# A change to a kernel

A Trainium2 kernel in Tile. Each change is traced through the code before it is run; then its result is given, and at the end why.

## The inputs

From the reference program:

~~~python
D_MODEL = 1024
BATCH = 1
SEQ = 1024
DEPTH = 1
GRID_W = 64
CTX_LEN = 256
HG_HEADS = 4
HG_DK = 128
HG_DV = 128
HG_KEY = HG_HEADS * HG_DK
HG_VAL = HG_HEADS * HG_DV
HG_CHUNK = 64
ATT_HEADS = 8
ATT_KV_HEADS = 2
ATT_HEAD_DIM = 64
ATT_GROUPS = ATT_HEADS // ATT_KV_HEADS
ATT_Q = ATT_HEADS * ATT_HEAD_DIM
ATT_KV = ATT_KV_HEADS * ATT_HEAD_DIM
Q_BLOCK = 128
ROPE_AXIS_DIM = ATT_HEAD_DIM // 2
ROPE_THETA = 10000.0
N_EXPERTS = 16
EC_CAPACITY_FACTOR = 2
EXPERT_FF = 1024
IN_SPLITS = (HG_KEY, HG_KEY, HG_KEY, HG_VAL, HG_VAL, ATT_Q, ATT_KV, ATT_KV, D_MODEL, D_MODEL)
IN_COLS = 3 * HG_KEY + 2 * HG_VAL + ATT_Q + 2 * ATT_KV + 2 * D_MODEL
N_MOD = 6
NORM_EPS = 1e-6
kernel_name = "hybrid_hgrn2_gqa_ec_moe_diffusion_layer"
_drawn_inputs = setup_inputs
def setup_inputs(seed: int = 0) -> dict:
    key = jax.random.key(seed)
    ks = jax.random.split(key, 24)
    n = jax.random.normal
    f32 = jnp.float32
    d = D_MODEL
    return {
        "x": n(ks[0], (BATCH, SEQ, d), f32),
        "c": n(ks[1], (BATCH, d), f32),
        "ctx": n(ks[2], (BATCH, CTX_LEN, d), f32),
        "c_ctx": n(ks[3], (d,), f32),
        "w_mod": n(ks[4], (DEPTH, d, N_MOD * d), f32) * (0.5 * d ** -0.5),
        "b_mod": n(ks[5], (DEPTH, N_MOD * d), f32) * 0.02,
        "norm1_g": 1.0 + 0.1 * n(ks[6], (DEPTH, d), f32),
        "norm2_g": 1.0 + 0.1 * n(ks[7], (DEPTH, d), f32),
        "w_in": n(ks[8], (DEPTH, d, IN_COLS), f32) * d ** -0.5,
        "hg_lb_logits": 0.5 * n(ks[9], (2, DEPTH + 1, HG_KEY), f32),
        "hg_norm_g": 1.0 + 0.1 * n(ks[10], (DEPTH, HG_VAL), f32),
        "q_norm_g": 1.0 + 0.1 * n(ks[11], (DEPTH, ATT_HEAD_DIM), f32),
        "k_norm_g": 1.0 + 0.1 * n(ks[12], (DEPTH, ATT_HEAD_DIM), f32),
        "w_branch_a": n(ks[13], (DEPTH, HG_VAL, d), f32) * HG_VAL ** -0.5,
        "w_branch_b": n(ks[14], (DEPTH, ATT_Q, d), f32) * ATT_Q ** -0.5,
        "w_out": n(ks[15], (DEPTH, d, d), f32) * d ** -0.5,
        "w_router": n(ks[16], (DEPTH, d, N_EXPERTS), f32) * d ** -0.5,
        "w_exp_gate": n(ks[17], (DEPTH, N_EXPERTS, d, EXPERT_FF), f32) * d ** -0.5,
        "w_exp_up": n(ks[18], (DEPTH, N_EXPERTS, d, EXPERT_FF), f32) * d ** -0.5,
        "w_exp_down": n(ks[19], (DEPTH, N_EXPERTS, EXPERT_FF, d), f32) * EXPERT_FF ** -0.5,
        "final_norm_g": 1.0 + 0.1 * n(ks[20], (d,), f32),
    }
def setup_inputs(seed=0):
    import zlib
    import numpy as np
    out = dict(_drawn_inputs(seed))
    spreads = {}
    factors = {'ctx': 8.0,
     'c_ctx': 5.05,
     'b_mod': 4.09,
     'norm2_g': 3.033,
     'hg_norm_g': 4.665,
     'q_norm_g': 8.0,
     'k_norm_g': 8.0}
    for name, (base, spread) in spreads.items():
        noise = np.random.default_rng([zlib.crc32(name.encode()), seed]).standard_normal(out[name].shape)
        drawn = base * np.exp(spread * noise) if base else spread * noise
        out[name] = __import__('jax').numpy.asarray(drawn.astype(out[name].dtype))
    for name, factor in factors.items():
        out[name] = (out[name] * factor).astype(out[name].dtype)
    return out
~~~

## The kernel

This version passes the check below. Parts that the changes do not touch are left out, as marked.

~~~python
from contextlib import ExitStack
import numpy as np
from collections import deque
import concourse.bass as bass
import concourse.tile as tile
from concourse import mybir
F32 = mybir.dt.float32
F32R = mybir.dt.float32r
BF = mybir.dt.bfloat16
I32 = mybir.dt.int32
U8 = mybir.dt.uint8
U16 = mybir.dt.uint16
AF = mybir.ActivationFunctionType
OP = mybir.AluOpType
AX = mybir.AxisListType
PSUM = bass.MemoryType.PSUM
DRAM = bass.MemoryType.DRAM
D = 1024
T = 1024
CT = 256
TT = T + CT
EPS = 1e-6
def view(t, off, dims):
    a = t if isinstance(t, bass.AP) else t[:]
# ... lines 25 to 42 stand in the diff
            if "space" not in kw:
                kw["side"] = side
        return tc.tile_pool(**kw)
    consts = top.enter_context(mkpool(name="consts", bufs=1))
    spill = top.enter_context(mkpool(name="spill", bufs=1, space=DRAM))
    rt = top.enter_context(mkpool(name="rt", bufs=1))
    wp = top.enter_context(mkpool(name="wp", bufs=1))
    wpx = top.enter_context(ExitStack())
    nw = [0]
    sgx = wpx.enter_context(ExitStack())
    stg = sgx.enter_context(mkpool(name="stg", bufs=3))
    SH = [0]
    def staged(emit_to, n, dst, p, eng=None):
        x = stg.tile([128, 512], F32, name="stg", tag="stg")
        with tc.high_priority(offset=SH[0]):
            (eng or nc.scalar.copy)(x[:, :n], p)
        nc.sync.dma_start(dst, x[:, :n])
    ident = consts.tile([128, 128], F32, name="ident")
    nc.sync.dma_start(ident, A["c_ident"])
# ... lines 62 to 121 left out
    def wload(src, kt, ncols, rowlen, off, hl=None):
        raw = wp.tile([128, 2048], F32, name="raw", tag="raw", bufs=1)
        if not hl:
            hl = [wp.tile([128, 2048], F32R, name="w" + x, tag="w%s%d" % (x, nw[0] % 2)) for x in ("hi", "lo")]
            nw[0] += 1
        hi, lo = hl
# ... lines 128 to 143 left out
    ws.specs = [[(A["w_in"], 8, 256, W_IN, c)] for c in order]
    ws.specs += [[(A[n], 4, 512, 1024, c * 512)] for n in ("w_branch_a", "w_branch_b") for c in range(2)]
    ws.specs += [[(A["w_out"], 8, 256, 1024, c * 256)] for c in range(2)]
    hxp = top.enter_context(ExitStack())
    hx_pool = hxp.enter_context(mkpool(name="hx", bufs=1))
    HX = [[hx_pool.tile([128, 8, 512], F32R, name="hx", tag=f"hx0{i}") for i in range(2)]]
    hcp = top.enter_context(ExitStack())
# ... lines 151 to 154 left out
    pp2x = top.enter_context(ExitStack())
# ... lines 156 to 191 left out
    with ExitStack() as st:
# ... lines 193 to 195 left out
        nc.sync.dma_start(cc[:8], A["c"].rearrange("a (k p) -> (a k) p", p=128))
        nc.sync.dma_start(cc[8:], A["c_ctx"].rearrange("(k p) -> k p", p=128))
        X = {}
        def xload(t):
            X[t] = pool.tile([128, D], F32, name="xt", tag="xt", bufs=4)
            nc.sync.dma_start(X[t], A["ctx"][0, t * 128:(t + 1) * 128] if t < 2 else A["x"][0, (t - 2) * 128:(t - 1) * 128])
# ... lines 202 to 204 left out
        for k in range(8):
            w = wp.tile([128, 2048], F32, name="wm", tag=("whi0", "wlo0", "whi1", "wlo1")[k % 4])
            nc.sync.dma_start(w, dram(A["w_mod"], k * 128 * 6144, [[6144, 128], [1, 2048]]))
# ... lines 208 to 212 left out
        nc.scalar.dma_start(n1, A["norm1_g"].rearrange("a (k p) -> (a k) p", p=128))
        bm = pool.tile([16, 128], F32, name="bm")
        nc.scalar.dma_start(bm, A["b_mod"][0, :2048].rearrange("(k p) -> k p", p=128))
        mf = pool.tile([128, 7, 128], F32, name="mf", tag="xnc")
        nc.gpsimd.dma_start(mf, A["c_masks"])
# ... lines 218 to 285 left out
                                       op0=OP.add, op1=OP.mult)
        def modulate(xt, dst, o, n, j):
            for k in range(8):
                (nc.gpsimd if k in MP else nc.vector).tensor_scalar(xt[:, k], xt[:, k], sv[:, k, j:j + 1], modc[:, k, j:j + 1], op0=OP.mult, op1=OP.add)
                split(dst[0][:, k, o:o + n], dst[1][:, k, o:o + n], xt[:, k])
        modulate(xnc, HC, 0, CT, 1)
        for t in range(10):
            if XB[t] > 7:
                normalise(t)
        for t in range(6):
            if XC[t] > 7:
                turn_in(t)
        (w,), ahead = ws.next()
        dense(natural(*w, to_v(0), range(2)))
        modulate(halves[0], HX[0], 0, 512, 0)
        for t in range(2, 6):
            if t - 2 < XD:
                dense(natural(*w, to_v(0), [t]))
            turn_in(t + 4)
# ... lines 305 to 312 stand in the diff
            eng.tensor_tensor(u(o, i), u(x, 1 - i), u(s, i), op=OP.mult)
    def gain_rows(rows, n):
        nc.scalar.dma_start(rows[:, 0], dram(A[n], 0, [[0, 128], [1, 64]]))
        for a in range(2):
            for f in range(2):
                nc.scalar.dma_start(rows[:, 1, a * 32 + f * 16:a * 32 + f * 16 + 16],
                                    dram(A[n], a * 32 + 16 - f * 16, [[0, 128], [1, 16]]))
    LK, KQ = -150, 2
    lbp = consts.tile([128, 2, 4], F32, name="lbp")
    lb1 = consts.tile([128, 2, 4], F32, name="lb1")
    with ExitStack() as st:
        pool = st.enter_context(mkpool("right", name="sa", bufs=2))
        pps = st.enter_context(mkpool(name="saps", bufs=1, space=PSUM))
        lg = pool.tile([16, 128], F32, name="lg", bufs=1)
        nc.scalar.dma_start(lg, A["hg_lb_logits"].rearrange("a l (h p) -> (a l h) p", p=128))
        pl = pps.tile([128, 16], F32, name="pl")
        (w,), ahead = ws.next()
        ahead()
        dense(natural(*w, to_v(1), range(10)))
# ... lines 332 to 346 left out
        for i, n in enumerate(("c_cos", "c_sin")):
            a = pool.tile([128, 8, 64], F32, name="rot", bufs=1, tag="rot%d" % i)
            nc.scalar.dma_start(a, A[n].rearrange("(t p) c -> p t c", p=128))
# ... lines 350 to 358 left out
        with tc.high_priority(offset=LK):
# ... lines 360 to 375 left out
        def keys_turn():
            for g in range(2):
                for t0 in range(0, 10, 4):
                    n = min(4, 10 - t0)
                    kd = [pool.tile([128, 4, 2, 64], F32R, name="kd", tag="kd%d" % i)[:, :n] for i in range(2)]
                    with tc.high_priority(offset=LK):
# ... lines 382 to 401 left out
        for hp in range(2):
            for d in range(2):
# ... lines 404 to 410 left out
                for k in range(4 * hp + 2 * d, 4 * hp + 2 * d + 2):
                    for j in range(2):
                        wm = pool.tile([128, 2048], F32, name="wm", tag="wm")
                        nc.sync.dma_start(wm, dram(A["w_mod"], k * 128 * 6144 + 2048 + j * 2048, [[6144, 128], [1, 2048]]))
# ... lines 415 to 419 left out
        sQ = spill.tile([4, 128, T], F32, name="sQ")
        def to_q(h):
            def emit(g, n, p):
                staged(None, n, sQ[h, :, g - CT:g - CT + n], p)
            return emit
        def q_proj(hp):
            (w,), ahead = ws.next()
            ahead()
            for m in range(2):
                yield from transposed(*w, m, to_q(hp * 2 + m), False)
        dense(q_proj(0))
        sel = pool.tile([128, 8, 8], F32, name="sel", bufs=1)
        nc.gpsimd.memset(sel, 0.0)
        nc.gpsimd.memset(view(sel, 0, [[9, 8]]), 1.0)
        br = pool.tile([8, 512], F32, name="br", bufs=1)
        nc.scalar.dma_start(br, A["b_mod"][0, 2048:].rearrange("(j c) -> j c", c=512))
        pr = pps.tile([8, 512], F32, name="pr")
        for j in range(8):
            nc.tensor.matmul(pr, sel[:, j], acc[:, j * 512:(j + 1) * 512], start=(j == 0), stop=(j == 7))
# ... lines 439 to 446 stand in the diff
    sAQ = spill.tile([8, 128, 512], F32, name="sAQ")
    FL = 2.9
    kvx = top.enter_context(ExitStack())
    kvp = kvx.enter_context(mkpool("right", name="kv", bufs=1))
    with ExitStack() as st:
        pool = st.enter_context(mkpool("right", name="hg", bufs=1))
        ps = st.enter_context(mkpool(name="hgps", bufs=3, space=PSUM))
        hgn = pool.tile([128, 512], F32, name="hgn")
        nc.sync.dma_start(hgn, dram(A["hg_norm_g"], 0, [[0, 128], [1, 512]]))
        def g_proj(hp):
            def emit(t, p):
                s = stg.tile([128, 512], F32, name="stg", tag="stg")[:, :256]
                nc.scalar.activation(s, p, AF.Sigmoid)
                nc.vector.tensor_tensor(s, s, p, op=OP.mult)
                nc.gpsimd.tensor_tensor(s, s, hgn[:, hp * 256:hp * 256 + 256], op=OP.mult)
                c = t - 2
                for m in range(2):
                    nc.sync.dma_start(sG[hp * 2 + m, c // 4, :, c % 4], s[:, m * 128:m * 128 + 128])
            (w,), ahead = ws.next()
# ... lines 466 to 539 left out
        def states(h, K, Z, acc, tt):
# ... lines 541 to 574 left out
                last = (d, i0, cs, kt)
            fill.run(0.8)
            advance(*last)
            fill.run(2.5)
            outs = []
            for g in range(2):
                gs = pool.tile([128, 4, 128], F32, name="gl", tag="gl", bufs=2)
                nc.sync.dma_start(gs, sG[h, g])
                p = ps.tile([128, 4, 128], F32, name="po", tag="po")
                for j in range(4):
                    c = 4 * g + j
                    cs = slice(c * 128, (c + 1) * 128)
                    nc.tensor.matmul(p[:, j], acc[:, c], V[:, 2 + c], start=True, stop=False)
                    nc.tensor.matmul(p[:, j], Z[:, 1, cs], S[:, 0, c], start=False, stop=False)
                    nc.tensor.matmul(p[:, j], Z[:, 0, cs], S[:, 1, c], start=False, stop=True)
                sq = pool.tile([128, 4, 128], F32, name="sq", tag="sq")
                nc.scalar.activation(sq, p, AF.Square)
                ss = pool.tile([128, 4], F32, name="hss", bufs=2)
                nc.vector.tensor_reduce(ss, sq, axis=AX.X, op=OP.add)
# ... lines 594 to 600 stand in the diff
                pt = ps.tile([128, 4, 128], F32, name="pot", tag="psc")
                for j in range(4):
                    nc.tensor.transpose(pt[:, j], gs[:, j], ident)
                staged(None, 512, sOH[h, :, g * 512:(g + 1) * 512], pt.rearrange("p a b -> p (a b)"))
        for h in range(4):
            if h == 2:
                fill.until("q1")
            a = levels(h)
            fill.until("g%d" % (h // 2))
            states(h, *a)
# ... lines 611 to 626 stand in the diff
        KT = []
        for g in range(2):
            KT.append(kvp.tile([128, 2, TT], F32R, name="kT", tag="K", bufs=2))
            nc.gpsimd.dma_start(KT[g], sKT[g])
        VS = kvp.tile([128, 2, 10, 128], F32R, name="vs", tag="F")
        pool = st.enter_context(mkpool("right", name="at", bufs=1))
        for t0 in range(0, 10, 4):
            n = min(4, 10 - t0)
            x = pool.tile([128, 4, 128], F32, name="av", tag="pT0", bufs=3)[:, :n]
            nc.sync.dma_start(x, sAV[t0:t0 + n].rearrange("t p c -> p t c"))
            for g in range(2):
                split(VS[:, g, t0:t0 + n, :64], VS[:, g, t0:t0 + n, 64:], x[:, :, g * 64:g * 64 + 64])
        rows = pool.tile([128, 4, 64], F32, name="rows", tag="on")
        gain_rows(rows, "q_norm_g")
        cq = pool.tile([128, 8, 64], F32, name="cq")
        sq = pool.tile([128, 8, 64], F32, name="sq")
        for i, (n, a) in enumerate((("c_cos", cq), ("c_sin", sq))):
            nc.scalar.dma_start(a, A[n].rearrange("(t p) c -> p t c", p=128))
            (nc.gpsimd, nc.vector)[i].tensor_tensor(a, a, rows[:, i:i + 1].to_broadcast([128, 8, 64]), op=OP.mult)
# ... lines 646 to 674 left out
        PT, SU = {}, {}
        SEG = ((0, 512, 5), (512, 512, 6), (1024, 256, 7))
        def softmax(t, g, h):
# ... lines 678 to 683 left out
            for a, (c0, n, _) in enumerate(SEG):
# ... lines 685 to 687 left out
                with tc.high_priority(offset=HP):
                    nc.vector.tensor_reduce(m[:, a:a + 1], s, axis=AX.X, op=OP.max)
                ss.append(s)
            hp = tc.high_priority(offset=HP)
            hp.__enter__()
            nc.vector.tensor_scalar(m[:, 4:7], m[:, :3], nsc, None, op0=OP.mult, op1=OP.min, accum_out=m[:, 7:8])
            for a, (c0, n, bufs) in enumerate(SEG):
                p = pool.tile([128, n], F32, name="p", tag="p%d" % a, bufs=bufs)
                nc.scalar.activation(p, ss[a], AF.Exp, bias=m[:, 7:8], scale=sc, accum_out=SU[t, g][:, a, h:h + 1])
                PT[t, g, h, a] = p
            hp.__exit__(None, None, None)
        HL, PV = {}, {}
        def turn(t, g, j):
            p = ps.tile([128, 4, 128], F32, name="ptp", tag="pt", bufs=NPT)
            for h in range(4):
                nc.tensor.transpose(p[:, h], PT[t, g, h, j // 4][:, (j % 4) * 128:(j % 4 + 1) * 128], ident)
            hl = [pool.tile([128, 512], F32R, name="pT", tag="pT%d" % i, bufs=3) for i in range(2)]
            split(hl[0], hl[1], p.rearrange("p a b -> p (a b)"))
            HL[t, g, j] = hl
        def values(t, g, j):
            if j == 0:
                PV[t, g] = ps.tile([128, 4, 128], F32, name="pv", tag="pv")
            hl = HL.pop((t, g, j))
            for i in range(2):
                nc.tensor.matmul(PV[t, g].rearrange("p a b -> p (a b)"), VS[:, g, j], hl[i],
                                 start=(j == 0 and i == 0), stop=(j == 9 and i == 1))
            if j == 9:
                o = pool.tile([128, 4, 128], F32, name="ov", tag="qb")
                nc.scalar.copy(o, PV[t, g])
                PV[t, g] = o
        def back(t, g):
            o = PV.pop((t, g))
            p = ps.tile([128, 4, 128], F32, name="pto", tag="pt", bufs=NPT)
            for h in range(4):
                nc.tensor.transpose(p[:, h], o[:, h], ident)
            rs = pool.tile([128, 4], F32, name="rs", tag="rs", bufs=2)
            nc.vector.tensor_reduce(rs, SU[t, g].rearrange("p a h -> p h a"), axis=AX.X, op=OP.add)
            nc.vector.reciprocal(rs, rs)
            on = pool.tile([128, 4, 64], F32, name="on", tag="on")
# ... lines 727 to 733 stand in the diff
            p = ps.tile([128, 4, 128], F32, name="pto", tag="pt", bufs=NPT)
            for h in range(2):
                nc.tensor.transpose(p[:, h], on[:, 2 * h:2 * h + 2].rearrange("p a d -> p (a d)"), ident)
            if BR:
                d = [BR[i][:, 2 * g:2 * g + 2, t * 128:(t + 1) * 128] for i in range(2)]
                split(d[0], d[1], p[:, :2])
                return
            direct[0] = t, g
            ot = stg.tile([128, 512], F32, name="stg", tag="stg")[:, :256]
            nc.scalar.copy(ot, p[:, :2].rearrange("p a b -> p (a b)"))
            nc.sync.dma_start(sOA[2 * g:2 * g + 2, :, t * 128:(t + 1) * 128].rearrange("k p c -> p k c"),
                              ot.rearrange("p (k c) -> p k c", k=2))
        def branch_in():
            for n in range(2):
                BA.append(hx_pool.tile([128, 2, 4, 512], F32R, name="ba", tag="hx0%d" % n))
                for k in range(4):
                    x = stg.tile([128, 512], F32, name="stg", tag="stg")
                    nc.sync.dma_start(x, sOH[k, :, n * 512:n * 512 + 512])
                    with tc.high_priority(offset=LB):
                        split(BA[n][:, 0, k], BA[n][:, 1, k], x)
                    yield
        def spilled_in():
            t, g = direct[0]
            for k in range(4):
                e = 128 * (t + (k < 2 or g == 1))
                for o in range(0, e, 512):
# ... lines 760 to 762 left out
                    with tc.high_priority(offset=LB):
# ... lines 764 to 787 left out
        for n, (t, g) in enumerate(seq):
# ... lines 789 to 791 left out
            for i in range(20 + LAG - 1):
# ... lines 793 to 796 left out
                if "ge70" in fill.done:
# ... lines 798 to 800 left out
                    if opened % BP == 0 and comes and next(comes[0], 1):
# ... lines 802 to 805 left out
                    softmax(*nxt, SI.index(i))
                fill.run(FB if BR else FA)
                if i % 2 and i >= LAG:
                    values(t, g, (i - LAG) // 2)
                if n and i == BK:
                    back(*seq[n - 1])
                if n and i == OK:
                    out_turn(*seq[n - 1])
                if g == 0 and t < 7 and i == QI:
                    q_turn(t + 1)
        for x in comes:
            for _ in x:
                pass
        pj.extend([lambda: ps.tile([128, 512], F32, name="pj", tag="s", bufs=NS)] * 2)
        fill.run(1.0)
        back(7, 1)
        fill.run(2.0)
        out_turn(7, 1)
        fill.until("ba")
# ... lines 825 to 832 stand in the diff
    mpx = []
    with ExitStack() as st:
        mpx.append(epx.enter_context(mkpool("right", name="mp", bufs=1)))
        mp = mpx[0]
        epa = epx.enter_context(mkpool("right", name="epa", bufs=1))
        ps = st.enter_context(mkpool(name="mgps", bufs=2, space=PSUM))
        wr = consts.tile([128, 8, 16], F32, name="wr", tag="masks")
        nc.sync.dma_start(wr, A["w_router"][0].rearrange("(k p) e -> p k e", p=128))
        hd = consts.tile([24, 128], F32, name="hd", tag="identr")
        nc.sync.dma_start(hd[:8], dram(A["norm2_g"], 0, [[128, 8], [1, 128]]))
        nc.sync.dma_start(hd[8:], dram(sMod, 1024, [[128, 16], [1, 128]]))
        cols = rt.tile([128, 24], F32, name="cols")
        c0 = rt.tile([128, 16], F32, name="c0")
        def head():
            pv = ps.tile([128, 512], F32, name="pvc", tag="pth")
            nc.tensor.transpose(pv[:, :24], hd, ident[:24, :24])
            nc.vector.tensor_copy(cols, pv[:, :24])
            nc.vector.scalar_tensor_tensor(cols[:, 16:], cols[:, 16:], 1.0, cols[:, :8], op0=OP.add, op1=OP.mult)
        def head2():
            pc = ps.tile([128, 512], F32, name="pc0", tag="pth")
            for k in range(8):
                nc.tensor.matmul(pc[:, :16], cols[:, 8 + k:9 + k].to_broadcast([128, 128]), wr[:, k], start=(k == 0), stop=(k == 7))
            nc.vector.tensor_copy(c0, pc[:, :16])
            nc.vector.tensor_tensor(wr, wr, cols[:, 16:, None].to_broadcast([128, 8, 16]), op=OP.mult)
        MG = [[[mp.tile([128, 4, 512], F32R, name="mg", tag="mg%d%d%d" % (i, c, n)) for n in range(2)] for c in range(2)] for i in range(2)]
        WO = {}
        WO[2] = [epa.tile([128, 2048], F32R, name="wo2", tag="eraw%d" % i) for i in range(2)]
# ... lines 860 to 866 stand in the diff
                    sgm = pool.tile([128, 512], F32, name="sgm", tag="sgm%d" % b, bufs=3)
                    nc.sync.dma_start(sgm, sGT[b, 4 * c + m, :, n * 512:n * 512 + 512])
                    nc.scalar.activation(sgm, sgm, AF.Sigmoid)
                    SG[c, m, n].append(sgm)
                x = stg.tile([128, 512], F32, name="ba", tag="stg")
                nc.sync.dma_start(x, sBA[4 * c + m, :, n * 512:n * 512 + 512])
                nc.gpsimd.tensor_tensor(x, x, SG[c, m, n][0], op=OP.mult)
                SG[c, m, n][0] = x
            for i in range(GA):
                gates(*steps[i])
            for i, (c, m, n) in enumerate(steps):
                if m == 0 and n == 0:
                    (w,), ahead = ws.next()
                    ahead()
                if i + GA < len(steps):
                    gates(*steps[i + GA])
                if i == HI:
                    head()
                if i == HI + 1:
                    head2()
                if i == 4:
                    WO[2] = wload(A["w_out"], 8, 256, 1024, 512, WO[2])
                ts = slice(n * 512, n * 512 + 512)
                mo = slice(m * 128, m * 128 + 128)
                o = SG.pop((c, m, n))
# ... lines 892 to 903 left out
        nc.scalar.dma_start(offs, A["c_offs"])
        iota = epc.tile([128, 129], F32, name="iota")
        nc.scalar.dma_start(iota, A["c_iota"])
        pcol = epc.tile([128, 1], F32, name="pcol")
        nc.scalar.dma_start(pcol, A["c_iota"][0:1, :128].rearrange("a p -> p a"))
# ... lines 909 to 922 left out
        WO[3] = wload(A["w_out"], 8, 256, 1024, 768, [pool.tile([128, 2048], F32R, name="wo3%d" % i) for i in range(2)])
# ... lines 924 to 928 left out
        nc.sync.dma_start(n2, dram(A["norm2_g"], 0, [[0, 128], [1, D]]))
        nc.vector.scalar_tensor_tensor(row["s2"], row["s2"], 1.0, n2, op0=OP.add, op1=OP.mult)
        mats = pool.tile([128, 2, 128], F32, name="mats", tag="h", bufs=1)
        nc.scalar.dma_start(mats, A["c_mats"])
# ... lines 933 to 935 left out
        def y_mm(t, c, k0=0, k1=8):
            ts = slice(t % 4 * 128, t % 4 * 128 + 128)
            if (t, c) not in PY:
                if c % 2 == 0 or (t, c) == (7, 3):
                    p = ps.tile([128, 512], F32, name="py", tag="pb%d" % (c == 2 or (c == 1)))
# ... lines 941 to 946 left out
        def y_part(t, c, nc_):
            ts, cs = slice(t * 128, (t + 1) * 128), slice(c * 256, (c + nc_) * 256)
            if c == 0:
                x = pool.tile([128, D], F32, name="xin", tag="xin", bufs=2)
                nc.sync.dma_start(x, A["x"][0, ts])
                x1 = pool.tile([128, D], F32, name="x1", tag="x1", bufs=3)
                ss = pool.tile([128, 4], F32, name="ss2", bufs=2)
                hT = pool.tile([128, 8, 128], F32, name="hT", tag="hT", bufs=1)
                X1[t] = [x, x1, ss, hT]
# ... lines 956 to 973 left out
        def x1_turn(t, c, nc_):
            _, x1, _, hT, *_ = X1[t]
# ... lines 976 to 978 left out
            (nc.vector.tensor_copy if c == 2 else nc.scalar.copy)(hT[:, 2 * c:2 * c + 2 * nc_], p)
        def router(t):
            _, _, _, hT, r = X1.pop(t)
            p = ps.tile([128, 512], F32, name="plg", tag="pth")[:, :16]
            for k in range(8):
                nc.tensor.matmul(p, hT[:, k], wr[:, k], start=(k == 0), stop=(k == 7))
            m = pool.tile([128, 4], F32, name="rm", tag="rm", bufs=2)
            e = pool.tile([128, 16], F32, name="re", tag="re", bufs=2)
            with tc.high_priority(offset=100):
# ... lines 988 to 993 left out
        def spread(t):
            ab = pool.tile([128, 16, 8], F32, name="affb", tag="affb")
            with tc.high_priority(offset=100):
# ... lines 997 to 1014 left out
                    y_part(t, 0, 2)
                    turns.append(lambda: x1_turn(t, 0, 2))
                if c > 1:
                    y_part(t, c, 1)
                    turns.append(lambda: x1_turn(t, c, 1))
            if c == 3:
                turns.append(lambda: router(t))
                turns.extend([lambda: None] * NN + [lambda: spread(t)])
        for c in (1, 3):
            for t in range(2):
                y_mm(t, c)
                after(t, c)
        for t in range(2, 8):
            for c in range(4):
                y_mm(t, c)
                for _ in range(TN[t]):
                    if turns:
                        turns.popleft()()
                after(t, c)
# ... lines 1034 to 1046 stand in the diff
    slots = [(epe, "early%d" % i) for i in range(EE)] + [(wp, "raw")] + mgs[0]
    slots += [(epa, "eraw%d" % i) for i in range(2)] + mgs[1] + [(wp, "w%s%d" % (x, i)) for i in range(2) for x in ("hi", "lo")]
    slots += [(epb, "eraw%d" % i) for i in range(RB)]
    CAP = 128
    pos = rt.tile([128, 16, 8], BF, name="pos")
    aux = rt.tile([128, 8, 16, 5], BF, name="aux")
    with ExitStack() as st:
        pool = st.enter_context(mkpool(name="tk", bufs=1))
        ps = st.enter_context(mkpool(name="tkps", bufs=1, space=PSUM))
        w3 = pool.tile([128, 8, 16], F32, name="w3")
        nc.gpsimd.tensor_copy(aux[:, :, :, 0], iota[:, :8, None].to_broadcast([128, 8, 16]))
        nc.gpsimd.tensor_copy(aux[:, :, :, 1], pcol[:, :, None].to_broadcast([128, 8, 16]))
        nc.gpsimd.tensor_copy(aux[:, :, :, 2], aff)
        nc.gpsimd.tensor_tensor(w3, aff, aux[:, :, :, 2], op=OP.subtract)
        nc.gpsimd.tensor_copy(aux[:, :, :, 3], w3)
        nc.gpsimd.tensor_tensor(aux[:, :, :, 4], w3, aux[:, :, :, 3], op=OP.subtract)
        base = None
        cand = of16[:, 0:1]
        for i in range(10):
            sh = 27 - 3 * i
# ... lines 1067 to 1112 left out
        base = basei
        pt = ps.tile([128, 128], F32, name="ptr")
        nc.tensor.transpose(pt, base.bitcast(F32).to_broadcast([128, 128]), ident)
        thr = pool.tile([128, 16], F32, name="thr")
        nc.vector.tensor_copy(thr, view(pt, 0, [[8, 16]]))
        tb = thr[:, None, :].to_broadcast([128, 8, 16])
        ge = pool.tile([128, 8, 2, 16], BF, name="ge")
        nc.vector.tensor_tensor(ge[:, :, 0], aff, tb, op=OP.is_gt)
        nc.vector.tensor_tensor(ge[:, :, 1], aff, tb, op=OP.is_equal)
        gt8 = pool.tile([128, 16], BF, name="gt8")
        with nc.allow_low_precision("counts up to 8"):
            nc.vector.tensor_reduce(gt8, ge[:, :, 0].rearrange("p t e -> p e t"), axis=AX.X, op=OP.add)
        pp2 = ps.tile([128, 8, 2, 16], F32, name="pp2")
        nc.tensor.matmul(pp2.rearrange("p a b c -> p (a b c)"), tri, ge.rearrange("p a b c -> p (a b c)"), start=True, stop=False)
        for j in range(7):
            nc.tensor.matmul(pp2[:, j + 1:].rearrange("p a b c -> p a (b c)"), onesb,
                             ge[:, j:j + 1].rearrange("p a b c -> p a (b c)").to_broadcast([128, 7 - j, 32]),
                             start=False, stop=False)
        nc.tensor.matmul(pp2[:, :, 1], onesb, gt8[:, None, :].to_broadcast([128, 8, 16]), start=False, stop=True)
# ... lines 1132 to 1140 stand in the diff
        g2 = epc.tile([128, D], F32, name="g2", tag="ar")
        GI, ohs = {}, [None]
        spare = [slots.pop()]
        eh = st.enter_context(mkpool(name="eh", bufs=1))
        def route(e):
            oh = epc.tile([128, 128, 8], BF, name="oh", tag="ar16")
            nc.vector.tensor_tensor(oh, iob, pos[:, e:e + 1].to_broadcast([128, 128, 8]), op=OP.is_equal)
            ohs[0] = oh
            p = ps.tile([128, 4, 128], F32, name="px", tag="pt")
            for t in range(8):
                nc.tensor.matmul(p[:, 0, :5], oh[:, :, t], aux[:, t, e], start=(t == 0), stop=(t == 7))
            idx = ep.tile([128, 1], I32, name="idx", tag="idx", bufs=3)
            ax = ep.tile([128, 8], F32, name="ax", tag="ax", bufs=3)
            nc.vector.tensor_scalar(idx, p[:, 0, 0:1], 128.0, p[:, 0, 1:2], op0=OP.mult, op1=OP.add)
            nc.vector.tensor_copy(ax[:, :5], p[:, 0, :5])
            nc.vector.scalar_tensor_tensor(ax[:, 6:7], ax[:, 0:1], 128.0, ax[:, 1:2], op0=OP.mult, op1=OP.add)
            gt = ep.tile([128, 1], F32, name="gt", tag="gt", bufs=3)
            nc.vector.tensor_tensor(ax[:, 5:6], ax[:, 2:3], ax[:, 3:4], op=OP.add)
            nc.vector.tensor_tensor(gt, ax[:, 5:6], ax[:, 4:5], op=OP.add)
            xe = ep.tile([128, D], F32, name="xe", tag="xe", bufs=1)
            nc.gpsimd.indirect_dma_start(out=xe, out_offset=None, in_=H,
                                         in_offset=bass.IndirectOffsetOnAxis(ap=idx[:, :1], axis=0))
            GI[e] = (idx, gt, xe, ax)
        XT = {}
        def enter(e, g):
            if g == 0:
                XT[e] = [ep.tile([128, 8, 128], F32R, name="xeT", tag="xeT%d" % i) for i in range(2)]
            hl, xe = XT[e], GI[e][2]
# ... lines 1169 to 1171 left out
            with tc.high_priority(offset=HE):
                split(hl[0][:, 4 * g:4 * g + 4], hl[1][:, 4 * g:4 * g + 4], p, XL)
# ... lines 1174 to 1189 left out
        def mmx(p, x, w, kh, hooks={}):
            for k, _ in enumerate(mm3g(p, (lambda k: x[0][:, 4 * kh + k], lambda k: x[1][:, 4 * kh + k]),
                                       (lambda k: w[0][:, k], lambda k: w[1][:, k]), 4, first=(kh == 0), last=(kh == 1))):
                if k in hooks:
                    hooks[k]()
        def hid_turn(hT, hd, n):
            if n == 0:
                h = ep.tile([128, 2, 8, 128], F32R, name="hdT", tag="hdT")
                hT[:] = [h[:, 0], h[:, 1]]
# ... lines 1199 to 1201 left out
            with tc.high_priority(offset=HE):
                split(hT[0][:, 4 * n:4 * n + 4], hT[1][:, 4 * n:4 * n + 4], p, HL)
        with tc.high_priority(offset=1000):
            route(0)
            if WM:
                pw = ps.tile([128, 512], F32, name="pw", tag="py")
# ... lines 1208 to 1212 left out
        for e in range(16):
            idx, gt, _, ax = GI.pop(e)
            x = XT.pop(e)
            hT, hds = [], []
            for n in range(2):
                pgu = []
                for i, nm in enumerate(("w_exp_gate", "w_exp_up")):
                    p = ps.tile([128, 512], F32, name="pgu", tag="pgu%d" % i)
                    for kh in range(2):
                        mmx(p, x, chunk(A[nm], e, n, kh), kh)
                        if n == 1 and i == 0 and kh == 0:
                            hid_turn(hT, hds[0], 0)
# ... lines 1225 to 1228 left out
                with tc.high_priority(offset=HE):
# ... lines 1230 to 1232 left out
            py = [ps.tile([128, 512], F32, name="pye", tag="py") for n in range(2)]
            hooks = {HK[0]: lambda: hid_turn(hT, hds[1], 1)}
            if e < 15:
                hooks.update({HK[1 + g]: lambda g=g: enter(e + 1, g) for g in range(2)})
            if e < 15:
                for kh in range(2):
                    for n in range(2):
                        o = 4 * (2 * kh + n)
                        mmx(py[n], hT, chunk(A["w_exp_down"], e, n, kh), kh, {k - o: f for k, f in hooks.items()})
                ye = eh.tile([128, D], F32, name="ye", tag="ye")
                for n in range(2):
                    cs = slice(n * 512, n * 512 + 512)
                    with tc.high_priority(offset=HE):
                        nc.vector.scalar_tensor_tensor(ye[:, cs], py[n], gt, g2[:, cs], op0=OP.mult, op1=OP.mult)
                nc.gpsimd.indirect_dma_start(out=ACC, out_offset=bass.IndirectOffsetOnAxis(ap=idx[:, :1], axis=0),
                                             in_=ye, in_offset=None, compute_op=OP.add)
                continue
            tm = ep.tile([128, 8], F32, name="tm")
            nc.vector.tensor_scalar(tm, iota[:, :8], -128.0, ax[:, 6:7], op0=OP.mult, op1=OP.add)
            oh = ep.tile([128, 8, 128], F32R, name="ohl", tag="xe")
            nc.vector.tensor_tensor(oh, iota[:, None, :128].to_broadcast([128, 8, 128]),
                                    tm[:, :, None].to_broadcast([128, 8, 128]), op=OP.is_equal)
            wd = [[chunk(A["w_exp_down"], e, n, kh) for kh in range(2)] for n in range(2)]
            X2, SS = {}, {}
            q, tag = slots.pop(0)
            fg = q.tile([128, 2, D], F32, name="fg", tag=tag)[:, 0]
            nc.sync.dma_start(fg, dram(A["final_norm_g"], 0, [[0, 128], [1, D]]))
            for t in range(0, 8, 2):
                q, tag = slots.pop(0)
                x2 = q.tile([128, 2, D], F32, name="x2", tag=tag)
# ... lines 1263 to 1272 stand in the diff
                YL[n] = hl
            def last_add(t, n):
                cs = slice(n * 512, n * 512 + 512)
                p = ps.tile([128, 512], F32, name="pl", tag="pgu%d" % (t % 2))
                for i in range(2):
# ... lines 1278 to 1284 stand in the diff
                if n == 0 and t in PF:
                    nc.gpsimd.tensor_tensor(X2[t][:, cs], X2[t][:, cs], fg[:, cs], op=OP.mult)
# ... lines 1287 to 1297 stand in the diff
                        nc.gpsimd.tensor_scalar(ss[:, 2:3], ss[:, :1], ss[:, 1:2], EPS, op0=OP.add, op1=OP.add)
                        nc.gpsimd.tensor_tensor(ss[:, 3:4], ss[:, 2:3], mhalf[:, :1], op=OP.pow)
                if t >= LT:
                    u = t - LT
                    if u in PF:
                        nc.scalar.activation(X2[u][:, :512], X2[u][:, :512], AF.Copy, scale=SS[u][:, 3:4])
                        nc.vector.scalar_tensor_tensor(X2[u][:, 512:], X2[u][:, 512:], SS[u][:, 3:4], fg[:, 512:], op0=OP.mult, op1=OP.mult)
                    else:
                        nc.vector.scalar_tensor_tensor(X2[u], X2[u], SS[u][:, 3:4], fg, op0=OP.mult, op1=OP.mult)
                    nc.sync.dma_start(out[0, u * 128:(u + 1) * 128], X2[u])
    epx.close()
def consts_np():
    t = np.arange(128)
    masks = np.zeros((128, 7, 128), np.float32)
    for l in range(7):
        h = 1 << l
        masks[:, l] = (t[:, None] // (2 * h) == t[None] // (2 * h)) & (t[:, None] // h != t[None] // h)
    inv = 10000.0 ** (-np.arange(0, 32, 2, dtype=np.float32) / np.float32(32))
    tk = np.arange(T)
    ang = np.stack([(tk // 64)[:, None] * inv, (tk % 64)[:, None] * inv], 1).astype(np.float32)
# ... lines 1318 to 1327 left out
def kernel(**inputs):
# ... lines 1329 to 1331 left out
    arrays, A = {}, {}
    host = {n: np.ascontiguousarray(inputs[n]) for n in _INS}
    host.update(consts_np())
    for n, a in host.items():
        arrays["in_" + n] = a
        A[n] = nc.dram_tensor("in_" + n, a.shape, mybir.dt.from_np(a.dtype), kind="ExternalInput").ap()
    out = nc.dram_tensor("out_0", (1, T, D), F32, kind="ExternalOutput").ap()
    with tile.TileContext(nc) as tc:
        layer(tc, A, out)
    r = run_bass_kernel_spmd(nc, [arrays], core_ids=[0])
    return r.results[0]["out_0"]
~~~

## The check

Each version is built for the chip and then run in the instruction-level simulator with its race detector on. The run must end, and the outputs must be finite and agree with the reference within bounds. A version can fail by a data race, a semaphore race, a deadlock, NaN or inf, wrong values, a read of memory that it has not written, or a refusal by the build. The simulator fills memory that was never written with NaN and refuses most reads of bytes that still belong to an earlier tile. Tile gives a tile its slot at its first write; tiles of one tag take their slots in the order in which the code first writes them, while other ready work may be reordered; a deadlock over slots is found when the kernel is built. The race detector takes semaphore waits and drains, with what follows from them, as order. Queue order serves between TensorE's matmuls and transposes, except in the row-tile case below; on another engine it does not order a compute instruction's write after an earlier compute instruction's read, whatever the distance. It also counts as data races, when nothing orders them, two engines on one PSUM bank and 32-partition quadrant, reads included; two matmuls from different row tiles of one tiling mode into one bank and quadrant; and two Pool instructions in which different Q7 cores both read or both write the same 16 partitions, the cores being counted from each operand's start partition. A wait on an engine's compute instruction covers its earlier compute instructions. Most reads of SBUF or PSUM bytes last written under another tensor's name are refused, padding included.

## Change 1, to the kernel above

~~~diff
--- before.py
+++ after.py
@@ -25,18 +25,12 @@
     return bass.AP(tensor=a.tensor, offset=a.offset + off, ap=[list(a.ap[0])] + [list(d) for d in dims])
 def dram(a, off, dims):
     return bass.AP(tensor=a.tensor, offset=a.offset + off, ap=[list(d) for d in dims])
-def layer(tc, A, out, dbg=None, stop=99):
+def layer(tc, A, out):
     nc = tc.nc
     with ExitStack() as top:
         top.enter_context(tc.manual_schedule(engines={mybir.EngineType.PE}))
-        _layer(tc, nc, top, A, out, dbg or {}, stop)
-def _layer(tc, nc, top, A, out, dbg, stop):
-    def dump(name, ap):
-        if name in dbg:
-            nc.sync.dma_start(dbg[name], ap)
-    def dumps(name, idx, ap):
-        if name in dbg:
-            nc.sync.dma_start(dbg[name][idx], ap)
+        _layer(tc, nc, top, A, out)
+def _layer(tc, nc, top, A, out):
     def mkpool(side="left", **kw):
         if kw.get("space") != DRAM:
             kw["reuse_waits"] = "tile"
@@ -305,8 +299,6 @@
         modulate(halves[1], HX[1], 0, 512, 0)
         ahead()
         dense(natural(*w, to_v(0), range(2 + XD, 10)))
-    if stop <= 1:
-        return
     def rope_swap(o, x, s, eng):
         for i in range(2):
             u = lambda a, j: a.rearrange("p h (a f) -> p h a f", a=2)[:, :, :, j * 16:j * 16 + 16]
@@ -439,8 +431,6 @@
         nc.vector.tensor_tensor(br, pr, br, op=OP.add)
         nc.sync.dma_start(sMod[0].rearrange("(j c) -> j c", c=512), br)
     hcp.close()
-    if stop <= 2:
-        return
     sOH = spill.tile([4, 128, T], F32, name="sOH")
     sG = spill.tile([4, 2, 128, 4, 128], F32, name="sG")
     sGT = spill.tile([2, 8, 128, T], F32, name="sGT")
@@ -594,7 +584,6 @@
                 r = rsqrt(pool, ss, 4, 1.0 / 128, "hr")
                 for j in range(4):
                     nc.vector.scalar_tensor_tensor(gs[:, j], p[:, j], r[:, j:j + 1], gs[:, j], op0=OP.mult, op1=OP.mult)
-                dumps("ohn", (h, g), gs)
                 outs.append(gs)
                 fill.run(2.5)
             for g, gs in enumerate(outs):
@@ -611,16 +600,14 @@
         fill.until("aq1")
     pp2x.close()
     pj.pop()
-    if stop <= 3:
-        return
     sOA = spill.tile([4, 128, T], F32, name="sOA")
     sBA = spill.tile([8, 128, T], F32, name="sBA")
     BA, BR, direct = [], [], [None]
-    FA, FB = 0.26, 0.28
+    FA, FB = 0.26, 0.27
     QV, F0, F1, SI = (0, 1), 16, 3.4, (1, 6, 11, 16)
     HI, SP_, BK, OK, PA, QI = 2, 600, 2, 10, 1, 14
     HP, LAG, LB = 300, 5, -100
-    BP = 6
+    BP = 8
     NS, NPT = 3, 3
     with ExitStack() as st:
         ps = st.enter_context(mkpool(name="atps", bufs=1, space=PSUM))
@@ -727,7 +714,6 @@
             nc.scalar.copy(on, p[:, :, 64:])
             nc.vector.tensor_tensor(on, on, p[:, :, :64], op=OP.add)
             nc.vector.tensor_tensor(on, on, rs[:, :, None].to_broadcast([128, 4, 64]), op=OP.mult)
-            dumps("oa", (t, g), on)
             PV[t, g] = on
         def out_turn(t, g):
             on = PV.pop((t, g))
@@ -825,8 +811,6 @@
         fill.pause, SH[0] = 0, 0
         del pj[1:]
     kvx.close()
-    if stop <= 4:
-        return
     H = spill.tile([T, D], F32, name="H")
     ACC = spill.tile([T, D], F32, name="ACC")
     epx = top.enter_context(ExitStack())
@@ -860,7 +844,7 @@
         with ExitStack() as st2:
             pool = st2.enter_context(mkpool("right", name="sg", bufs=1))
             steps = [(c, m, n) for c in range(2) for m in range(4) for n in range(2)]
-            SG, GA = {}, 3
+            SG, GA = {}, 2
             def gates(c, m, n):
                 SG[c, m, n] = []
                 for b in range(2):
@@ -1034,13 +1018,12 @@
         while turns:
             turns.popleft()()
     wpx.close()
-    if stop <= 5:
-        return
     EE, RB, RH = 2, 1, 3
     HL, XL = None, None
     HE, SP, WM = 200, 2, 11
     HK = (3, 9, 12)
-    LT, PF, PT, PN, HN = 2, range(7), 8, 0, 200
+    LA = (2, 4, 4, 4, 1)
+    LT, PF = 2, range(7)
     nchunk, was = [0], []
     epb = epx.enter_context(mkpool("right", name="epb", bufs=1))
     mgs = [[(mpx[0], "mg%d%d%d" % (i, c, n)) for c in range(2) for i in range(2)] for n in range(2)]
@@ -1132,9 +1115,6 @@
         w = pool.tile([128, 8, 2, 16], F32, name="w")
         nc.vector.tensor_tensor(w, pp2, ge, op=OP.mult)
         nc.vector.tensor_tensor(pos.rearrange("p e t -> p t e"), w[:, :, 0], w[:, :, 1], op=OP.add)
-        dump("pos", pos)
-    if stop <= 6:
-        return
     with ExitStack() as st:
         ep = st.enter_context(mkpool(name="ep", bufs=1))
         ps = st.enter_context(mkpool(name="eps", bufs=2, space=PSUM))
@@ -1263,10 +1243,11 @@
                 nc.sync.dma_start(x2, ACC[t * 128:t * 128 + 256].rearrange("(a p) c -> p a c", p=128))
                 X2[t], X2[t + 1] = x2[:, 0], x2[:, 1]
             YL = {}
+            ylp = [ep.tile([128, 2, 512], F32R, name="ylp", tag="xeT%d" % i) for i in range(2)]
             def last_ye(n):
                 cs = slice(n * 512, n * 512 + 512)
                 y = eh.tile([128, 512], F32, name="yl", tag="ye")
-                hl = [ep.tile([128, 512], F32R, name="ylp", tag="xeT%d" % i).rearrange("p c -> p c") for i in range(2)]
+                hl = [h[:, n] for h in ylp]
                 with tc.high_priority(offset=HE):
                     nc.vector.scalar_tensor_tensor(y, py[n], gt, g2[:, cs], op0=OP.mult, op1=OP.mult)
                     split(hl[0], hl[1], y)
@@ -1278,7 +1259,7 @@
                     nc.tensor.matmul(p, oh[:, t], YL[n][i], start=(i == 0), stop=(i == 1))
                 if n == 0:
                     SS[t] = ep.tile([128, 4], F32, name="fss", bufs=8)
-                with tc.high_priority(offset=(HE if t < PT else 0) if n == 0 else (HN if t < PN else 0)):
+                with tc.high_priority(offset=HE if n == 0 else 0):
                     nc.vector.tensor_tensor(X2[t][:, cs], X2[t][:, cs], p, op=OP.add)
                     sq = epc.tile([128, 512], F32, name="fsq", tag="ar16")
                     nc.scalar.activation(sq, X2[t][:, cs], AF.Square, scale=1.0 / 32, accum_out=SS[t][:, n:n + 1])
@@ -1287,11 +1268,13 @@
             mmx(py[0], hT, wd[0][0], 0, {1: lambda: hid_turn(hT, hds[1], 1)})
             mmx(py[0], hT, wd[0][1], 1)
             last_ye(0)
-            mmx(py[1], hT, wd[1][0], 0, {3: lambda: [last_add(t, 0) for t in range(2)]})
-            mmx(py[1], hT, wd[1][1], 1, {k: (lambda k=k: [last_add(t, 0) for t in ((2, 3), (4, 5), (6, 7))[k]]) for k in range(3)})
+            mmx(py[1], hT, wd[1][0], 0, {3: lambda: [last_add(t, 0) for t in range(LA[0])]})
+            mmx(py[1], hT, wd[1][1], 1, {k: (lambda k=k: [last_add(t, 0) for t in range(LA[k], LA[k + 1])]) for k in range(3)})
             last_ye(1)
             for t in range(8 + LT):
                 if t < 8:
+                    for u in range(max(LA[3], t + LA[4]), min(8, t + LA[4] + 1)) if t else range(LA[3], min(8, LA[4] + 1)):
+                        last_add(u, 0)
                     last_add(t, 1)
                     ss = SS[t]
                     with tc.high_priority(offset=HE):
~~~

### Trace

1. Hunks in order.
- `layer`/`_layer` lose `dbg` and `stop`; `dump`/`dumps` go, with three calls and six `if stop <= n: return`.
- `FB` 0.28→0.27, `BP` 6→8: pace of filler work and of the branch-input generators in attention (tags `stg`, `hx00`, `hx01`).
- `GA` 3→2: gate prefetch depth (tags `sgm0`, `sgm1`, `stg`).
- `LA = (2, 4, 4, 4, 1)` is new; `PT, PN, HN` go.
- `ylp`: two `[128, 2, 512]` F32R tiles on `xeT0`/`xeT1`, made once, in place of two `[128, 512]` tiles per `last_ye`.
- `last_add`: simpler priority expression.
- The hooks and final loop place `last_add(t, 0)` differently (PSUM tags `pgu0`/`pgu1`, SBUF `ar16`, `fss`).

2. Does the debug removal drop an instruction or a wait? `kernel` calls `layer(tc, A, out)`, so `dbg` was `{}` and `stop` 99. Each `if name in dbg` was false and no return was taken. The removed lines emitted nothing. The printed calls `dumps("ohn"...)`, `dumps("oa"...)` and `dump("pos", pos)` are all removed. Any call in omitted lines cannot be seen.

3. `PT, PN, HN`: who reads them? The printed reader is the old priority expression in `last_add`, now `offset=HE if n == 0 else 0`. Old values: t is always below 8, so n=0 gave HE=200; `t < 0` is never true, so n=1 gave 0. The priorities are identical. `PT` now stays the softmax dict from attention, and nothing printed after this point reads it.

4. `GA = 2`. Before the loop, gates(0) and gates(1). At i=0 gates(2), at i=7 gates(9), at i=13 gates(15), and i=14 gives 16 < 16, false. All 16 steps are filled before their `SG.pop`, since step i was made at i-2. Live `sgm%d` tiles at a step: i, i+1, i+2, three against `bufs=3`. For `stg` the same three against three slots; earlier it was four, with the fourth write waiting on step i's consumer. Slot demand falls. Could the shared `stg` tag be held by another user here? None is printed in this loop, and the lower depth cannot lengthen the chain of waits.

5. `BP = 8`, `FB = 0.27`. The generator advances when `opened % BP == 0`. There are 24 trips (20 + LAG - 1) per block. Can the generators end incomplete? After the loop `for x in comes: for _ in x: pass` drains them, before `fill.until("ba")`. Can the split between direct spill and `BR` lose a block? `out_turn` writes `BR` if it exists, else sets `direct[0] = t, g` and stores to `sOA`; `spilled_in` computes `e` from that `direct[0]`, which stops moving once `BR` exists. The boundary is computed, not assumed at a fixed trip.

6. Can filler work read `BA` before it is appended, now that loading is slower? The guard near `"ge70" in fill.done` and the pause lie in omitted lines. `fill.pause, SH[0] = 0, 0` after the drain shows that a pause exists, yet its condition is not visible. `FB` also slows the filler slightly. This stays an unseen point, not a fault in the printed lines.

7. `ylp` space and slots. The `xeT%d` tiles are `[128, 8, 128]` F32R, 4096 B per partition; the new ones are 2·512·4 = 4096 B. The slot size is unchanged. The earlier owner is expert 15's `XT`, popped as `x` and last read in the gate/up `mmx` calls; `enter(e + 1, g)` is only hooked for e < 15. The `tile()` call comes before the `mmx(py[0]...)` calls, but the slot is taken at the first write, `split` in `last_ye(0)`. The wait is on matmuls already issued earlier on TensorE, so no cycle forms.

8. Is each half written before it is read? `hl = [h[:, n] for h in ylp]` gives `[128, 512]` slices. `last_ye(0)` writes half 0 in both tiles and `last_ye(1)` half 1. `last_add(t, n)` reads `YL[n][i]`, exactly the half written under the same tile. The moving operand is 512 contiguous fp32r, one bank of output, legal. The halves are disjoint bytes, so writing half 1 does not harm a later `last_add(4..7, 0)`. With the old form, tile 1 would have displaced tile 0; that is precisely why the merged tile is needed, and the late reads find half 0 intact.

9. `y` on tag `ye`: the second `y` is written in `last_ye(1)` after the first `split` read it; nothing else reads `y`. The late `last_add` calls read `hl`, not `y`.

10. Hooks by hand. Kh=0 hook 3: range(2) → 0, 1, after `last_ye(0)`. Kh=1: k=0 range(2,4) → 2, 3; k=1 range(4,4) empty; k=2 range(4,4) empty.

11. Final loop by hand. The expression parses as `(range(max...)) if t else range(LA[3], ...)`.
- t=0: range(4, 2), empty. t=1: range(4, 3), empty. t=2: range(4, 4), empty.
- t=3: range(4, 5) → 4. t=4: range(5, 6) → 5. t=5: 6. t=6: range(7, 8) → 7. t=7: range(8, 8), empty.
- t=8, 9 skip the block.

So n=0 runs once for each of 0..7, and always at least one trip before `last_add(t, 1)`. `SS[t]` exists when `ss = SS[t]` is taken, and columns 0 and 1 are both written before the Pool sum. `fss` has 8 buffers for 8 tiles.

12. PSUM in the new interleave. Tags `pgu0` and `pgu1` have two banks each, beside `pt` and `py`: 8 banks, unchanged. Order at t=3: (4,0) on `pgu0`, (3,1) on `pgu1`; t=4: (5,0) on `pgu1`, (4,1) on `pgu0`. Every tile is freed by its own VectorE add, whose only inputs are that tile and `X2`. Could priority 200 of (5,0) against 0 of (3,1) tangle the single `ar16` slot? First writes of a tag follow code order, so Square(3,1) takes it before Square(5,0); its add depends on an earlier matmul. No later work feeds an earlier item.

13. `X2` hazards. For t in PF, Pool multiplies columns 0..511 by `fg` after Square reads them, and `last_add(t, 1)` touches 512..1023. The ACT scale of u = t-2 comes after both, e.g. u=4 at t=6, with (4,0) issued at t=3. The inner `u` is rebound by `u = t - LT` before use. Tile tracks these read/write pairs on the tile, so semaphores follow. Pool operands start at partition 0, so cores match.

14. Weighing. No certain fault appears. The riskiest new access is `last_add(4..7, 0)` reading half 0 after `last_ye(1)`; `hl = [h[:, n] for h in ylp]` closes it. The residual risk is the omitted guard around filler pacing with `BP = 8`. The forecast is that the version passes.

Verdict before the run: it passes the check (chance of passing: 88 in 100).

### Result

The version passed the check.

## Why change 1 passed

A near version deadlocked:

~~~text
DeadlockException: Deadlock detected!
Tile ylp_16950 (needed by I-16953, InstTensorCopy from kernel.py::76) is waiting for a slot of tag 'xeT0' of pool 'ep' (bufs=1); all of that tag's slots are held by ylp_16891.
If the tiles on a line above must be live at the same time, raise bufs= for their tag or give some of them another tag.
  line 1342, in kernel: with tile.TileContext(nc) as tc:
~~~

From that version to this one (the hunks that bear on the fault; 10 others are left out):

~~~diff
--- before.py
+++ after.py
@@ -1035,12 +1019,10 @@
             turns.popleft()()
     wpx.close()
-    if stop <= 5:
-        return
     EE, RB, RH = 2, 1, 3
     HL, XL = None, None
     HE, SP, WM = 200, 2, 11
     HK = (3, 9, 12)
-    LA = (0, 2, 4, 4, 0)
-    LT, PF, PT, PN, HN = 2, (3, 4, 5, 6, 7), 8, 0, 200
+    LA = (2, 4, 4, 4, 1)
+    LT, PF = 2, range(7)
     nchunk, was = [0], []
     epb = epx.enter_context(mkpool("right", name="epb", bufs=1))
@@ -1265,8 +1244,9 @@
                 X2[t], X2[t + 1] = x2[:, 0], x2[:, 1]
             YL = {}
+            ylp = [ep.tile([128, 2, 512], F32R, name="ylp", tag="xeT%d" % i) for i in range(2)]
             def last_ye(n):
                 cs = slice(n * 512, n * 512 + 512)
                 y = eh.tile([128, 512], F32, name="yl", tag="ye")
-                hl = [ep.tile([128, 512], F32R, name="ylp", tag="xeT%d" % i).rearrange("p c -> p c") for i in range(2)]
+                hl = [h[:, n] for h in ylp]
                 with tc.high_priority(offset=HE):
                     nc.vector.scalar_tensor_tensor(y, py[n], gt, g2[:, cs], op0=OP.mult, op1=OP.mult)
~~~

The place most likely to break is expert 15, where `last_add(4..7, 0)` now runs in the final loop, after `last_ye(1)`. Those matmuls read `YL[0][i]`, the split of output half 0.

In the near version each `last_ye` made its own `[128, 512]` tile on `xeT%d`, and that tag has one slot. `last_ye(1)` then needs the slot held by the `ylp` of `last_ye(0)`. That slot is freed only after the `last_add(4..7, 0)` matmuls, because `LA = (0, 2, 4, 4, 0)` also leaves those four to the final loop. TensorE is under `manual_schedule`, so its order stays as written: `last_add(0, 1)`, which needs the second tile, stands before `last_add(4, 0)`, which must release the first. That is a cycle. The message agrees: the later `ylp` waits for `xeT0`, "all of that tag's slots are held by" an earlier `ylp`.

Here `ylp = [ep.tile([128, 2, 512], F32R, ...)]` is made once and `hl = [h[:, n] for h in ylp]` picks a half. No second slot is requested. The tile takes 4096 bytes per partition, the size of the `xeT` tiles before it, and the two halves are disjoint. That a slot is taken at the first write comes from the check's text; that the earlier `ylp` still holds it when the later one is first written comes from the message.

The trace in hindsight. The forecast was right. Steps 7, 8 and 11 decided it: slot taken at the first write, half 0 kept in the same tile, and n=0 issued once for each t, with 4 to 7 at trips 3 to 6. One phrase in step 8 is false: "tile 1 would have displaced tile 0". With one slot tile 1 waits, and the near version's build ended in a deadlock. The recounts of hooks, loop trips, 4096 bytes, 8 banks and 24 trips hold. Step 6 rested on left-out lines; the pass settles that doubt for `BP = 8` and `FB = 0.27` in this check. It says nothing about the chip.

To carry over. When reads of a one-slot tile are moved past the point where the next tile of that tag is written, and the reading engine keeps code order, check whether a reader of the new tile stands before the last reader of the old one; one tile holding both halves removes that wait.
